# A change to a kernel

A Trainium2 kernel in Tile. Each change is traced through the code before it is run; then its result is given, and at the end why.

## The inputs

From the reference program:

~~~python
D_MODEL = 1024
BATCH = 1
SEQ = 256
DEPTH = 2
CTX_LEN = 256
GRID_W = 64
N_EVEN = (DEPTH + 1) // 2
N_ODD = DEPTH // 2
RMS_EPS = 1e-6
ADA_STD = 0.5 * D_MODEL ** -0.5
A_HEADS = 4
A_DK = 128
A_DV = 128
A_CHUNK = 64
A_WIDTH = A_HEADS * A_DV
B_GROUPS = 4
B_CH = 128
B_CHUNK = 128
B_WIDTH = B_GROUPS * B_CH
MIX_WIDTH = A_WIDTH + B_WIDTH
EVEN_IN = 3 * A_HEADS * A_DK + 2 * A_WIDTH + 2 * B_WIDTH
C_HEADS = 8
C_NOPE = 128
C_ROPE = 64
C_V = 128
C_QRANK = 384
C_KVRANK = 256
C_IN = C_QRANK + C_KVRANK + C_ROPE
Q_BLOCK = 128
ROPE_THETA = 10000.0
ATTN_SCALE = (C_NOPE + C_ROPE) ** -0.5
M_GROUPS = 4
M_PER_GROUP = 8
M_EXPERTS = M_GROUPS * M_PER_GROUP
M_TOPK = 2
M_FF = 512
M_ROWS = 256
kernel_name = 'hybrid_hgrn2_gmlp_mla_hmoe_dit'
_drawn_inputs = setup_inputs
def setup_inputs(seed: int = 0) -> dict:
    key = jax.random.key(seed)
    ks = iter(jax.random.split(key, 32))
    nrm = lambda shape, s: jax.random.normal(next(ks), shape, jnp.float32) * s
    gain = lambda shape: 1.0 + nrm(shape, 0.01)
    D = D_MODEL
    return {
        'x': nrm((BATCH, SEQ, D), 1.0),
        'c': nrm((BATCH, D), 1.0),
        'ctx': nrm((BATCH, CTX_LEN, D), 1.0),
        'c_ctx': nrm((D,), 1.0),
        'ada_w': nrm((DEPTH, D, 6 * D), ADA_STD),
        'ada_b': nrm((DEPTH, 6 * D), 0.01),
        'norm_mix_g': gain((DEPTH, D)),
        'norm_ffn_g': gain((DEPTH, D)),
        'ev_w_in': nrm((N_EVEN, D, EVEN_IN), D ** -0.5),
        'ev_lb_logits': nrm((N_EVEN + 1, A_HEADS * A_DK), 0.1),
        'ev_onorm_g': gain((N_EVEN, A_DV)),
        'ev_sgu_g': gain((N_EVEN, B_WIDTH)),
        'ev_w_s': nrm((N_EVEN, B_GROUPS, B_CHUNK, B_CHUNK), B_CHUNK ** -0.5),
        'ev_b_s': 1.0 + nrm((N_EVEN, B_GROUPS, B_CHUNK), 0.01),
        'ev_w_out': nrm((N_EVEN, MIX_WIDTH, D), MIX_WIDTH ** -0.5),
        'od_w_in': nrm((N_ODD, D, C_IN), D ** -0.5),
        'od_q_norm_g': gain((N_ODD, C_QRANK)),
        'od_w_uq': nrm((N_ODD, C_QRANK, C_HEADS * (C_NOPE + C_ROPE)), C_QRANK ** -0.5),
        'od_kv_norm_g': gain((N_ODD, C_KVRANK)),
        'od_w_ukv': nrm((N_ODD, C_KVRANK, C_HEADS * (C_NOPE + C_V)), C_KVRANK ** -0.5),
        'od_w_out': nrm((N_ODD, C_HEADS * C_V, D), (C_HEADS * C_V) ** -0.5),
        'moe_w_r1': nrm((DEPTH, D, M_GROUPS), D ** -0.5),
        'moe_b_r1': nrm((DEPTH, M_GROUPS), 0.01),
        'moe_w_r2': nrm((DEPTH, M_GROUPS, D, M_PER_GROUP), D ** -0.5),
        'moe_b_r2': nrm((DEPTH, M_GROUPS, M_PER_GROUP), 0.01),
        'moe_w_gu': nrm((DEPTH, M_EXPERTS, D, 2 * M_FF), D ** -0.5),
        'moe_w_dn': nrm((DEPTH, M_EXPERTS, M_FF, D), M_FF ** -0.5),
        'final_g': gain((D,)),
    }
def setup_inputs(seed=0):
    import zlib
    import numpy as np
    out = dict(_drawn_inputs(seed))
    spreads = {}
    factors = {'ctx': 2.858,
     'ada_b': 3.233,
     'norm_mix_g': 6.736,
     'norm_ffn_g': 5.628,
     'ev_lb_logits': 3.142,
     'ev_onorm_g': 8.0,
     'ev_sgu_g': 8.0,
     'ev_b_s': 8.0,
     'od_q_norm_g': 22.312,
     'od_kv_norm_g': 37.821,
     'moe_b_r1': 7.78,
     'moe_b_r2': 8.0,
     'final_g': 38.539}
    for name, (base, spread) in spreads.items():
        noise = np.random.default_rng([zlib.crc32(name.encode()), seed]).standard_normal(out[name].shape)
        drawn = base * np.exp(spread * noise) if base else spread * noise
        out[name] = __import__('jax').numpy.asarray(drawn.astype(out[name].dtype))
    for name, factor in factors.items():
        out[name] = (out[name] * factor).astype(out[name].dtype)
    return out
~~~

## The kernel

This version passes the check below. Parts that the changes do not touch are left out, as marked.

~~~python
from contextlib import ExitStack
import concourse.bass as bass
import concourse.tile as tile
from concourse import mybir
F32 = mybir.dt.float32
BF = mybir.dt.bfloat16
F32R = mybir.dt.float32r
I32 = mybir.dt.int32
AF = mybir.ActivationFunctionType
OP = mybir.AluOpType
AX = mybir.AxisListType
PSUM = bass.MemoryType.PSUM
DRAM = bass.MemoryType.DRAM
D = 1024
EPS = 1e-6
KC = 8
# ... lines 17 to 20 left out
def body(ctx, tc, I, out, dbg=None, stop=None):
    nc = tc.nc
    dbg = dbg or {}
    def open_wxa(l, n):
        wst = ExitStack()
        return wst, [wst.enter_context(tc.tile_pool(name=f"wxa{l}", bufs=n, side="right", reuse_waits="tile"))] * n
    consts = ctx.enter_context(tc.tile_pool(name="consts", bufs=1))
    wpa = ctx.enter_context(tc.tile_pool(name="wpa", bufs=2))
    wpb = ctx.enter_context(tc.tile_pool(name="wpb", bufs=2))
    dram = ctx.enter_context(tc.tile_pool(name="dram", bufs=1, space=DRAM))
    sm = ctx.enter_context(tc.tile_pool(name="sm", bufs=2))
    mm = nc.tensor.matmul
    tp = nc.tensor.transpose
    act = nc.scalar.activation
    V = nc.vector
# ... lines 36 to 39 left out
    xcp = ctx.enter_context(tc.tile_pool(name="xcp", bufs=1, reuse_waits="tile"))
    xx, xctx = consts.tile([128, 2, D], F32, name="xx"), xcp.tile([128, 2, D], F32, name="w")
    xs = [xx[:, 0], xx[:, 1], xctx[:, 0], xctx[:, 1]]
    for t in range(4):
        src = I["x"][0] if t < 2 else I["ctx"][0]
        nc.sync.dma_start(xs[t], src[(t % 2) * 128:(t % 2 + 1) * 128, :])
    iota = consts.tile([128, 128], F32, name="iota")
    nc.gpsimd.iota(iota, pattern=[[1, 128]], base=1, channel_multiplier=0, allow_small_or_imprecise_dtypes=True)
    ident = consts.tile([128, 128], F32, name="ident")
    nc.gpsimd.iota(ident, pattern=[[1, 128]], base=0, channel_multiplier=-1, allow_small_or_imprecise_dtypes=True)
    before = consts.tile([128, 128], BF, name="before")
    V.tensor_scalar(before, ident, 0.0, None, op0=OP.is_gt)
    V.tensor_scalar(ident, ident, 0.0, None, op0=OP.is_equal)
    ones = consts.tile([128, 128], BF, name="ones")
    V.memset(ones, 1.0)
    class Ps:
        def __init__(self, st, name, nacc, nbt, nad=0, ngu=0, ndn=0):
            self.pool = st.enter_context(tc.tile_pool(name=name, bufs=1, space=PSUM, reuse_waits="tile"))
            self.n = {"mm": nacc, "bt": nbt, "ad": nad, "gu": ngu, "dn": ndn}
# ... lines 59 to 65 left out
    def rsqrt(ss, n, inv, base=None):
# ... lines 67 to 69 left out
        if base is None:
# ... lines 71 to 75 left out
        V.tensor_tensor(a, y, y, op=OP.mult)
        V.tensor_tensor(a, a, v, op=OP.mult)
        V.tensor_scalar(a, a, -0.5, 1.5, op0=OP.mult, op1=OP.add)
        V.tensor_tensor(y, y, a, op=OP.mult)
# ... lines 80 to 82 left out
    def rstd_of(t, width, inv, junk=None):
        ss = sm.tile([128, 1], F32, name="ss", bufs=4)
        act(junk_of(width) if junk is None else junk, t, AF.Square, accum_out=ss)
        return rsqrt(ss, 1, inv)
    def split(src, H, L, eng=None):
        act(H, src, AF.Copy)
        (eng or V).tensor_tensor(L, src, H, op=OP.subtract)
    def mm3(out, lh, ll, rh, rl, start, stop):
        mm(out, lh, rh, start=start, stop=False, skip_group_check=True)
        mm(out, lh, rl, start=False, stop=False, skip_group_check=True)
        return mm(out, ll, rh, start=False, stop=stop, skip_group_check=True)
    def bcast_row(pool, src, n, name, eng=nc.scalar, **kw):
        t = pool.tile([128, n], F32, name=name, **kw)
        eng.dma_start(t, bass.AP(tensor=src.tensor, offset=src.offset, ap=[[0, 128], [1, n]]))
        return t
    def spread(dst, rows, Q, tag):
        for c in range(2):
            p = Q(tag, (128, 4, 128))
            for j in range(4):
                mm(p[:, j, :], ident[0:8, 4 * c + j, None].to_broadcast([8, 128]), rows, start=True, stop=True)
            act(dst[:, 512 * c:512 * c + 512], p.rearrange("p j n -> p (j n)"), AF.Copy)
    class Router:
        def __init__(self, l, NT, rs, cp, Q, eng=nc.gpsimd):
            self.l, self.NT, self.Q = l, NT, Q
            self.hs = [None] * NT
            self.mod = None
# ... lines 109 to 112 left out
            eng.dma_start(wr[:, :, 0:4], I["moe_w_r1"][l].rearrange("(p k) g -> p k g", k=KC))
            for g in range(4):
                eng.dma_start(wr[:, :, 8 * g + 8:8 * g + 16], I["moe_w_r2"][l, g].rearrange("(p k) e -> p k e", k=KC))
            b1, b2 = I["moe_b_r1"][l], I["moe_b_r2"][l]
            eng.dma_start(br[:, 0:4], bass.AP(tensor=b1.tensor, offset=b1.offset, ap=[[0, 128], [1, 4]]))
            eng.dma_start(br[:, 8:40], bass.AP(tensor=b2.tensor, offset=b2.offset, ap=[[0, 128], [1, 32]]))
# ... lines 119 to 131 left out
        def fold(self, cp):
            C, l = self.NT // 2, self.l
            col = cp.tile([128, C, 2, KC], F32, name="rcol")
            for c in range(C):
                nc.scalar.dma_start(col[:, c], mod[l, 3:5, c].rearrange("g (p k) -> p g k", k=KC))
# ... lines 137 to 139 left out
            for c in range(C):
# ... lines 141 to 143 left out
                V.tensor_tensor(wA, self.wr, col[:, c, 0, :, None].to_broadcast([128, KC, 40]), op=OP.mult)
                V.tensor_reduce(s1, wA.rearrange("p k e -> p e k"), axis=AX.X, op=OP.add)
                p = self.Q("bt")
                mm(p[:, 0:40], one, s1, start=True, stop=True)
                V.tensor_tensor(bS, p[:, 0:40], self.br, op=OP.add)
                V.tensor_tensor(wA, self.wr, col[:, c, 1, :, None].to_broadcast([128, KC, 40]), op=OP.mult)
                self.wA.append(wA)
                self.bS.append(bS)
        def half(self, t):
            ss = sm.tile([128, 1], F32, name="ss", bufs=4)
            act(junk_of(512), xs[t][:, 0:512], AF.Square, accum_out=ss)
            V.tensor_scalar(self.v0[:, t:t + 1], ss, 1.0 / D, EPS, op0=OP.mult, op1=OP.add)
        def tile(self, t):
            cp, Q, c = self.cp, self.Q, t // 2
            ss = sm.tile([128, 1], F32, name="ss", bufs=4)
            act(junk_of(512), xs[t][:, 512:1024], AF.Square, accum_out=ss)
            rstd = rsqrt(ss, 1, 1.0 / D, self.v0[:, t:t + 1])
            xT = self.hp.tile([128, KC, 128], F32, name=self.hn, bufs=2)
            xv = xs[t].rearrange("t (p k) -> t k p", k=KC)
            for kk in range(2):
                p = Q("bt", (128, 4, 128))
                for k in range(4):
                    tp(p[:, k, :], xv[:, kk * 4 + k, :], ident)
                act(xT[:, kk * 4:kk * 4 + 4, :], p, AF.Copy)
            pl = Q("bt")
            for k in range(KC):
                mm(pl[:, 0:40], xT[:, k, :], self.wA[c][:, k, :], start=k == 0, stop=k == KC - 1)
            V.scalar_tensor_tensor(self.lg[:, t, :], pl[:, 0:40], rstd, self.bS[c], op0=OP.mult, op1=OP.add)
            return rstd
        def rows(self, t, rstd, hs, A=None, S=None):
            self.hs[t] = hs
            if A is None:
# ... lines 176 to 179 left out
                h2 = self.hp.tile([128, D], F32, name=self.hn, bufs=2)
# ... lines 181 to 183 left out
            h2 = self.cp.tile([128, D], F32, name="h2", bufs=2)
# ... lines 185 to 189 left out
        def route(self, t0, t1):
# ... lines 191 to 194 left out
            def first_hot(x, m, name):
# ... lines 196 to 198 left out
                V.tensor_tensor(qf, x, m[:, :, None].to_broadcast(e), op=OP.is_equal)
                V.scalar_tensor_tensor(qf, qf, -16.0, self.io8[:, None, :].to_broadcast(e), op0=OP.mult, op1=OP.add)
                mn = small([5], name + "m").rearrange("p t g -> p (t g)")
                V.tensor_reduce(mn, qf, axis=AX.X, op=OP.min)
                V.tensor_tensor(qf, qf, mn[:, :, None].to_broadcast(e), op=OP.is_equal)
# ... lines 204 to 214 left out
            def chosen(dst, h):
                for i in range(NT):
                    V.tensor_tensor(dst[:, i].rearrange("p (g e) -> p g e", g=4), h[:, i, 1:5, :],
                                    h1[:, i, 0, 0:4, None].to_broadcast([128, 4, 8]), op=OP.mult)
            chosen(Mb[:, ts], hb)
            prk = Q("bt", (128, 4, 32))
            for i in range(NT):
                t = t0 + i
                mm(prk[:, i, :], before, Mb[:, t, :], start=i == 0, stop=t == 0, skip_group_check=True)
                for u in range(t):
                    mm(prk[:, i, :], ones, Mb[:, u, :], start=False, stop=u == t - 1, skip_group_check=True)
# ... lines 226 to 228 left out
            V.tensor_tensor(ge, lg[:, :, 0:4], m1[:, :, 0:1].to_broadcast([128, NT, 4]), op=OP.subtract)
# ... lines 230 to 240 left out
            V.tensor_tensor(w1, w1, gs.to_broadcast([128, NT, 5]), op=OP.mult)
            V.tensor_tensor(w2, w1, w2, op=OP.mult)
            for h, w in ((hb, w1), (h2, w2)):
                src = h1 if h is hb else h2
                V.tensor_tensor(h.rearrange("p t g e -> p (t g) e"), src.rearrange("p t g e -> p (t g) e"),
                                w.rearrange("p t g -> p (t g)")[:, :, None].to_broadcast([128, NT * 5, 8]), op=OP.mult)
            V.tensor_tensor(fl(hw), fl(hb), fl(h2), op=OP.add)
            chosen(self.wsel[:, ts], hw)
        def blocks(self, cp, Q):
            pc = Q("bt")
            for u in range(self.NT):
                mm(pc[:, 0:32], ones, self.Mb[:, u, :], start=u == 0, stop=u == self.NT - 1)
            nbm = cp.tile([128, 256], F32, name="hh", bufs=2).rearrange("p (e i) -> p e i", i=8)
            V.tensor_copy(nbm, pc[:, 0:32, None].to_broadcast([128, 32, 8]))
            V.tensor_tensor(nbm, nbm, self.thr[:, None, :].to_broadcast([128, 32, 8]), op=OP.is_gt)
# ... lines 256 to 259 left out
    mark = {}
    def load(src, pool, eng=nc.sync):
        r = []
        for i in range(src.shape[0] // 512):
            w = pool.tile([128, 4, src.shape[1]], F32, name="w")
            mark["load"] = eng.dma_start(w, src[i * 512:(i + 1) * 512, :].rearrange("(k p) n -> p k n", p=128))
            r.append(w)
        return r
    mod = dram.tile([2, 6, 2, D], F32, name="mod")
    def even_layer(HL, main):
        pst = ExitStack()
        P = Ps(pst, "ps0", 4, 3, 1)
        W_in, W_out = I["ev_w_in"][0], I["ev_w_out"][0]
        rs = main.enter_context(tc.tile_pool(name="rs0", bufs=1, reuse_waits="tile"))
        ast = ExitStack()
        ap = ast.enter_context(tc.tile_pool(name="ada", bufs=1))
        with ExitStack() as st:
            ep = st.enter_context(tc.tile_pool(name="early", bufs=1))
            mp = st.enter_context(tc.tile_pool(name="mix0", bufs=1))
            rst = ExitStack()
            rp = rst.enter_context(tc.tile_pool(name="raw", bufs=5, side="right", reuse_waits="tile"))
            crow = rp.tile([40, 128], F32, name="crow", bufs=1)
            for i, (src, n) in enumerate(((I["c"][0], 8), (I["c_ctx"], 8), (I["norm_mix_g"][0], 8), (I["ada_b"][0, 0:2 * D], 16))):
                nc.scalar.dma_start(crow[8 * i:8 * i + n, :], src.rearrange("(k p) -> k p", p=128))
            cst = ap.tile([128, KC, 32], F32, name="cst")
            V.memset(cst, 0.0)
            pc = P("bt")
            tp(pc[:, 0:40], crow, ident[0:40, 0:40])
            ce = ep.tile([128, 40], F32, name="ce")
            act(ce[:, 0:16], pc[:, 0:16], AF.Exp, scale=-1.0)
            sigmoid_of(ce[:, 0:16])
            V.tensor_tensor(cst[:, :, 0:2], pc[:, 0:16].rearrange("p (c k) -> p k c", c=2),
                            ce[:, 0:16].rearrange("p (c k) -> p k c", c=2), op=OP.mult)
            V.tensor_copy(ce[:, 16:40], pc[:, 16:40])
            gmix, bcol = ce[:, 16:24], ce[:, 24:40]
            sbi = ap.tile([24, 24, 2], F32, name="sbi")
            nc.gpsimd.iota(sbi, pattern=[[1, 24], [0, 2]], base=0, channel_multiplier=-1,
                           allow_small_or_imprecise_dtypes=True)
            V.tensor_scalar(sbi, sbi, 0.0, None, op0=OP.is_equal)
            blk = ep.tile([128, 128], F32, name="blk")
            V.memset(blk, 0.0)
            V.memset(blk[0:64, 0:64], 1.0)
            V.memset(blk[64:128, 64:128], 1.0)
            jp = ep.tile([128, 128], F32, name="jp")
            nc.gpsimd.iota(jp, pattern=[[1, 128]], base=0, channel_multiplier=-1, allow_small_or_imprecise_dtypes=True)
            tri = {}
            for nm, op in (("inc0", OP.is_ge), ("inc1", OP.is_le), ("sfx0", OP.is_lt), ("sfx1", OP.is_gt)):
                tri[nm] = ep.tile([128, 128], F32R if nm[0] == "s" else F32, name=nm)
# ... lines 308 to 352 stand in the diff
            dg = rp.tile([128, 4, 128], F32, name="diag", bufs=1)
# ... lines 354 to 361 stand in the diff
                if k % 2:
                    act(raw[k], p, AF.Copy)
# ... lines 364 to 381 stand in the diff
                                    op0=OP.mult, op1=OP.add)
                    split(raw[k][:, cs_], hH[c][:, k, :], hL[c][:, k, :])
            def tok(a, k, t):
                return a[t // 2][:, k, (t % 2) * 128:(t % 2 + 1) * 128]
            def load_head(h, pool):
                r = []
                for i in range(2):
                    w = pool.tile([128, 4, 4, 128], F32, name="w")
                    for part in range(4):
                        nc.sync.dma_start(w[:, :, part, :],
                                          W_in[i * 512:(i + 1) * 512, part * 512 + h * 128:part * 512 + (h + 1) * 128]
# ... lines 393 to 409 stand in the diff
            def proj(aH, aL, nxt, pre=None):
                w = ahead.pop(0)
                acc = [P("mm") for _ in range(4)]
                for k in range(KC):
                    if pre is not None:
                        pre(k)
                    WH = mp.tile([128, 512], F32R, name="WH", bufs=4)
                    WL = mp.tile([128, 512], F32R, name="WL", bufs=4)
                    split(w[k // 4][:, k % 4, :], WH, WL)
                    for t in range(4):
                        mm3(acc[t], tok(aH, k, t), tok(aL, k, t), WH, WL, k == 0, k == KC - 1)
                    between(k, nxt, pre is not None)
                return acc
            def evac(t, dst, p):
                act(dst, p, AF.Copy) if t % 2 else V.tensor_copy(dst, p)
            ada_ahead()
            acc = proj(hH, hL, lambda: load_head(0, wpa), modulated)
            rst.close()
            gst = ExitStack()
            gp = gst.enter_context(tc.tile_pool(name="gla", bufs=1, side="right", reuse_waits="tile"))
            lb = gp.tile([128, 512], F32, name="lb")
            olb = gp.tile([128, 512], F32, name="olb")
            with tc.issue_after(mark["load"].ins):
                ong = bcast_row(mp, I["ev_onorm_g"][0], 128, "ong", eng=nc.sync)
                l0 = bcast_row(gp, I["ev_lb_logits"][0], 512, "qT", bufs=2, eng=nc.sync)
                l1 = bcast_row(gp, I["ev_lb_logits"][1], 512, "qT", bufs=2, eng=nc.sync)
                sgug = bcast_row(mp, I["ev_sgu_g"][0], 512, "sgug", eng=nc.sync)
                bsr = mp.tile([4, 128], F32, name="bsr")
                nc.sync.dma_start(bsr, I["ev_b_s"][0])
                wsr = gp.tile([128, 4, 128], F32, name="q")
                nc.sync.dma_start(wsr, I["ev_w_s"][0].rearrange("g t s -> t g s"))
                R = Router(0, 4, rs, ap, P, nc.sync)
            sg = mp.tile([128, 4, 512], F32, name="sg")
            for t in range(4):
                evac(t, sg[:, t, :], acc[t])
            for t in range(4):
# ... lines 446 to 450 left out
                nc.gpsimd.tensor_tensor(sv_, sv_, ong[:, None, :].to_broadcast([128, 4, 128]), op=OP.mult)
            pws = P("bt")
            for g in range(4):
                tp(pws[:, g * 128:(g + 1) * 128], wsr[:, g, :], ident)
            wsT = mp.tile([128, 4, 128], F32, name="wsT")
            V.tensor_copy(wsT.rearrange("p g t -> p (g t)"), pws)
            pbs = P("bt")
            tp(pbs[:, 0:4], bsr, ident[0:4, 0:4])
# ... lines 459 to 471 left out
            def head_proj(h, nxt):
                w = ahead.pop(0)
                acc = [P("mm") for _ in range(4)]
                for k in range(KC):
                    WH = mp.tile([128, 512], F32R, name="WH", bufs=4)
                    WL = mp.tile([128, 512], F32R, name="WL", bufs=4)
# ... lines 478 to 488 left out
                pq = P("bt")
                for t in range(4):
                    tp(pq[:, t * 128:(t + 1) * 128], q[:, t, :], ident)
                qT = gp.tile([128, 512], F32, name="qT", bufs=2)
                act(qT, pq, AF.Copy)
                H[h] = (qT, f, v)
            catO = mp.tile([128, 4, 512], F32, name="catO")
            def gla(h):
                qT, f, v = H.pop(h)
# ... lines 498 to 501 left out
                V.tensor_tensor(f8, f8, olb[:, None, hs].to_broadcast([128, 8, 128]), op=OP.mult)
                V.tensor_tensor(f8, f8, lb[:, None, hs].to_broadcast([128, 8, 128]), op=OP.add)
                lf = gp.tile([128, 4, 2, 128], F32, name="lf")
                act(lf.rearrange("p t d n -> p (t d n)"), ff, AF.Ln)
                kk = f
                V.tensor_scalar(ff, ff, -1.0, 1.0, op0=OP.mult, op1=OP.add)
                qd, kd, kt, S, dec = {}, {}, {}, {}, {}
                for d in range(2):
                    pb = P("bt")
# ... lines 511 to 521 left out
                    pk = P("bt")
                    for t in range(4):
                        tp(pk[:, t * 128:(t + 1) * 128], kk[:, t, d, :], ident)
                    V.tensor_tensor(kd[d], kd[d], pk, op=OP.mult)
                    px = P("bt", (128, 4, 128))
                    lH = gp.tile([128, 4, 128], F32R, name="lH")
                    lL = gp.tile([128, 4, 128], F32R, name="lL")
                    act(lH, lf[:, :, d, :], AF.Copy)
# ... lines 530 to 534 left out
                    nc.gpsimd.tensor_tensor(kt[d], kt[d], kk[:, :, d, :], op=OP.mult)
                for d in range(2):
                    psc = P("bt", (128, 4, 128))
# ... lines 538 to 540 left out
                    V.copy_predicated(am[d], tri[f"inc{d}"].bitcast(I32)[:, None, :].to_broadcast([128, 4, 128]), psc)
# ... lines 542 to 545 left out
                for d in range(2):
                    S[d] = gp.tile([128, 7, 128], F32, name=f"S{d}")
                    pd = [P("bt", (128, 4, 128)) for _ in range(2)]
                    for i in range(7):
                        t, hf = order[d][i]
                        sl = slice(64 * hf, 64 * hf + 64)
                        mm(pd[hf][:, i // 2, :], kt[d][sl, t, :], v[sl, t, :], start=True, stop=True)
                    for i in range(7):
                        t, hf = order[d][i]
                        if i == 0:
                            V.tensor_copy(S[d][:, 0, :], pd[hf][:, 0, :])
                        else:
                            V.scalar_tensor_tensor(S[d][:, i, :], S[d][:, i - 1, :], dec[d][:, t * 2 + hf:t * 2 + hf + 1],
                                                   pd[hf][:, i // 2, :], op0=OP.mult, op1=OP.add)
                po = P("bt", (128, 4, 128))
                for t in range(4):
                    mm(po[:, t, :], as_[:, t, :], v[:, t, :], start=t == 0, stop=False, skip_group_check=True)
                for i in range(1, 8):
                    for d in range(2):
                        t, hf = order[d][i]
                        mm(po[64 * hf:64 * hf + 64, t, :], qd[d][:, t * 128 + 64 * hf:t * 128 + 64 * hf + 64],
                           S[d][:, i - 1, :], start=False, stop=i == 7, skip_group_check=True)
# ... lines 568 to 572 left out
                V.tensor_tensor(o2, po, rstd[:, :, None].to_broadcast([128, 4, 128]), op=OP.mult)
                V.tensor_tensor(o2, o2, sg[:, :, hs], op=OP.mult)
                pt = P("bt")
                for t in range(4):
                    tp(pt[:, t * 128:(t + 1) * 128], o2[:, t, :], ident)
                act(catO[:, h, :], pt, AF.Copy)
# ... lines 579 to 595 left out
            head_proj(0, lambda: load_head(1, wpa))
# ... lines 597 to 600 left out
            for h in range(1, 4):
                gla(h - 1)
                head_proj(h, (lambda: load(W_in[:, 3072:3584], wpa)) if h == 3 else (lambda: load_head(h + 1, wpa)))
# ... lines 604 to 607 left out
            acc = proj(hH, hL, lambda: load(W_in[:, 2560:3072], wpa))
# ... lines 609 to 611 left out
            for t in range(4):
# ... lines 613 to 621 left out
                pv = P("bt", (128, 4, 128))
                for g in range(4):
                    mm(pv[:, g, :], wsT[:, g, :], gv[:, g * 128:(g + 1) * 128], start=True, stop=True)
                V.tensor_tensor(sv[:, t].rearrange("p (g c) -> p g c", g=4), pv,
                                bsc[:, :, None].to_broadcast([128, 4, 128]), op=OP.add)
            acc = proj(hH, hL, lambda: load(W_out[:, 0:512], wpa))
# ... lines 628 to 630 left out
            ahead.append(load(W_out[:, 512:1024], wxa[-1]))
            cH += [HL.tile([128, KC, 256], F32R, name=f"hH{c}") for c in range(2)]
            cL += [HL.tile([128, KC, 256], F32R, name=f"hL{c}") for c in range(2)]
            for t in range(4):
# ... lines 635 to 637 left out
                pt = P("bt", (128, 4, 128))
                for g in range(4):
                    tp(pt[:, g, :], gu[:, g * 128:(g + 1) * 128], ident)
                evac(t, sv[:, t].rearrange("p (g c) -> p g c", g=4), pt)
            w = ahead.pop(0)
            acc0 = [P("mm") for _ in range(4)]
            for k in range(KC):
                cat_split(k)
                WH = mp.tile([128, 512], F32R, name="WH", bufs=4)
                WL = mp.tile([128, 512], F32R, name="WL", bufs=4)
                split(w[k // 4][:, k % 4, :], WH, WL)
                for t in range(4):
                    mm3(acc0[t], tok(cH, k, t), tok(cL, k, t), WH, WL, k == 0, k == KC - 1)
                if k in (1, 4) and adaq:
                    ada_next()
        with ExitStack() as st:
            cp = st.enter_context(tc.tile_pool(name="out0", bufs=1, reuse_waits="tile"))
            R.cp = R.hp = cp
            R.hn = "h2T"
            def residual(t, half, p):
                hs = slice(half * 512, (half + 1) * 512)
                if t % 2 == 0:
                    g_ = mod[0, 2, t // 2]
                    gates[half] = cp.tile([128, 512], F32, name="gate", bufs=2)
                    nc.scalar.dma_start(gates[half], bass.AP(tensor=g_.tensor, offset=g_.offset + half * 512,
                                                            ap=[[0, 128], [1, 512]]))
                y = cp.tile([128, 512], F32, name="ymix", bufs=2)
                V.tensor_tensor(y, p, gates[half], op=OP.mult)
                (V if half else nc.gpsimd).tensor_tensor(xs[t][:, hs], xs[t][:, hs], y, op=OP.add)
            gates = {}
            R.fold(cp)
            ada_ahead(wpa)
            for t in range(4):
                residual(t, 0, acc0[t])
            rows, w, WH, WL = {}, ahead[0], [], []
            for t in range(4):
                c = t // 2
                if t % 2 == 0:
                    rows[c] = (bcast_row(cp, mod[0, 4, c], D, "rA"), bcast_row(cp, mod[0, 3, c], D, "rS"))
                acc = P("mm")
                for k in range(KC):
                    if t == 0:
                        WH.append(cp.tile([128, 512], F32R, name=f"WH{k}"))
                        WL.append(cp.tile([128, 512], F32R, name=f"WL{k}"))
                        split(w[k // 4][:, k % 4, :], WH[k], WL[k])
                    mm3(acc, tok(cH, k, t), tok(cL, k, t), WH[k], WL[k], k == 0, k == KC - 1)
# ... lines 684 to 691 stand in the diff
                ada_next()
        ast.close()
        pst.close()
        return wst, wxa, R
    def moe(R, wxa, nwb, out=None):
        l, NT, cm, wsel, nb, nx, hs = R.l, R.NT, R.cm, R.wsel, R.nb, R.nx, R.hs
        with ExitStack() as st:
            mo = st.enter_context(tc.tile_pool(name=f"moe{l}", bufs=1, reuse_waits="tile"))
            Q = Ps(st, f"psm{l}", 0, 1, 3, 2, 2)
            gate = [bcast_row(mo, mod[l, 5, c], D, f"gt{c}", eng=nc.gpsimd) for c in range(NT // 2)]
            if out is not None:
                fgr = mo.tile([8, 128], F32, name="fgr")
                nc.gpsimd.dma_start(fgr, I["final_g"].rearrange("(k p) -> k p", p=128))
            wxb = st.enter_context(tc.tile_pool(name=f"wxb{l}", bufs=nwb, reuse_waits="tile"))
            n_load = 6 * NE
            if l == 0:
                turn = [wpb] * 2 + [wpa] * 2 + wxa + [wxb] * nwb
                turn = [turn[(i - n_load) % len(turn)] for i in range(len(turn))]
            else:
                turn = [wpb] * 2 + [wpa] * 2 + wxa + [xcp] + [wxb] * nwb
            loads = []
            def load_to(n):
                for i in range(len(loads), min(n, n_load)):
                    p, j = divmod(i, 12)
                    e, j, src = (2 * p + j // 4, j % 4, I["moe_w_gu"]) if j < 8 else (2 * p + (j - 8) // 2, j % 2, I["moe_w_dn"])
                    w = turn[i % len(turn)].tile([128, 2, D], F32, name="w")
                    if i >= n_load - 4:
                        c = (i - n_load + 4) // 2
                        v = w.rearrange("p k (h n) -> p (k h) n", h=2)
                        for e in range(2):
                            nc.sync.dma_start(v[:, 2 * e:2 * e + 2],
                                              src[l, NE - 2 + e, j * 256:(j + 1) * 256, c * 512:(c + 1) * 512]
                                              .rearrange("(k p) n -> p k n", p=128))
                        loads.append(v)
                        continue
                    nc.sync.dma_start(w, src[l, e, j * 256:(j + 1) * 256, :].rearrange("(k p) n -> p k n", p=128))
                    loads.append(w)
            def onehots(places, io, name="P", bufs=1):
                a, n = places.shape[2], io.shape[1]
                P = mo.tile([128, NT, a * n], F32R, name=name, bufs=bufs)
                V.tensor_tensor(P.rearrange("p t (a n) -> p t a n", a=a),
                                io[:, None, None, :].to_broadcast([128, NT, a, n]),
                                places[:, :, :, None].to_broadcast([128, NT, a, n]), op=OP.is_equal)
                return P
            def weigh(P, b, weights):
# ... lines 737 to 739 left out
                V.tensor_tensor(Pw.rearrange("p t (a n) -> p t a n", a=a),
                                P[:, :, 128 * b:128 * b + 128].bitcast(F32).rearrange("p t (a n) -> p t a n", a=a),
                                weights[:, :, :, None].to_broadcast([128, NT, a, n]), op=OP.mult)
                return Pw
            def gather(P, xT, q0=0, q1=4):
                n = P.shape[2]
                m = 512 // n
                for cb in range(2 * q0 // m, 2 * q1 // m):
                    px = Q("ad", (128, m, n))
                    for j in range(m):
                        k = cb * m + j
                        for i in range(2 * NT):
                            t, part = divmod(i, 2)
                            mm(px[:, j, :], hs[t][:, part, 128 * k:128 * k + 128], P[:, t, :],
                               start=i == 0, stop=i == 2 * NT - 1)
                    if R.mod is None:
                        if cb % 2:
                            act(xT[:, cb * m:cb * m + m], px, AF.Copy)
# ... lines 758 to 760 left out
                    for j in range(m):
                        k = cb * m + j
                        S, A = [R.mod[:, g, k:k + 1] for g in range(2)]
# ... lines 764 to 767 left out
            def back(Pw):
                pt = Q("bt", (128, 4, 128))
                for t in range(NT):
                    tp(pt[:, t, :], Pw[:, t, :], ident)
                ws = mo.tile([128, 1], F32, name="ws", bufs=2)
                act(junk_of(NT * 128), pt[:, 0:NT, :].rearrange("p t n -> p (t n)"), AF.Copy, accum_out=ws)
                PT = mo.tile([128, NT, 128], F32R, name="PT", bufs=2)
                V.tensor_scalar(PT, pt[:, 0:NT, :], 0.0, None, op0=OP.is_gt)
                return PT, ws
# ... lines 777 to 795 left out
            def turned(h):
                ph = Q("bt", (128, 2, 2, 2, CAP))
                for par in range(2):
                    for j in range(2):
                        tp(ph[:, par, j].rearrange("p c s -> p (c s)"), h[par][:, j * 128:(j + 1) * 128], ident)
                r = []
                for par in range(2):
                    hT = mo.tile([128, 2, 2, CAP], F32, name="hT", bufs=2)
                    act(hT.rearrange("p c j s -> p j c s"), ph[:, par], AF.Copy)
                    r.append(hT)
# ... lines 806 to 817 left out
            def finish(hT, w, PT, ws, fg):
                py = [Q("dn") for _ in range(2)]
                z = [[Q(n) for n in ("gu", "ad")] for _ in range(2)]
                o_ = mo.tile([128, 2, D], F32, name="xT", bufs=1)
# ... lines 822 to 824 left out
                for c in range(2):
                    cs_ = slice(c * 512, (c + 1) * 512)
                    for t in range(2):
                        mm(z[t][c], ident, xs[t][:, cs_], start=True, stop=False, skip_group_check=c == 0)
# ... lines 829 to 832 left out
                    y.append(yy[:, c])
                    V.scalar_tensor_tensor(y[c], py[c], ws, gate[0][:, cs_], op0=OP.mult, op1=OP.mult)
# ... lines 835 to 837 left out
                for c in range(2):
                    cs_ = slice(c * 512, (c + 1) * 512)
                    for t in range(2):
                        if c:
                            mm(z[t][c], PT[:, t, :].bitcast(F32), y[c], start=False, stop=True)
                        else:
                            for part in range(2):
                                mm(z[t][c], PT[:, t, :], y0[:, part], start=False, stop=part == 1, skip_group_check=True)
                    for t in range(2):
# ... lines 847 to 849 left out
                        if c == 0:
                            V.tensor_scalar(v0[:, t:t + 1], ss, 1.0 / D, EPS, op0=OP.mult, op1=OP.add)
                            continue
                        rstd = rsqrt(ss, 1, 1.0 / D, v0[:, t:t + 1])
                        V.tensor_scalar(o[t], o[t], rstd, None, op0=OP.mult)
                        (nc.sync, nc.scalar)[t].dma_start(out[0, t * 128:(t + 1) * 128, :], o[t])
            def settle(hT, w, PT, ws):
                py = [Q("dn") for _ in range(2)]
                ysx = mo.tile([128, 2, 2, 512], F32, name="xT", bufs=1)
                for c in range(2):
# ... lines 860 to 865 left out
                    for i in range(2):
                        y = ys[:, i]
                        V.scalar_tensor_tensor(y, py[c], ws, gate[i][:, cs_], op0=OP.mult, op1=OP.mult)
# ... lines 869 to 876 left out
                        for t in (2 * i, 2 * i + 1):
                            cb = Q("ad")
# ... lines 879 to 881 left out
            def down(hT, wd, ws):
# ... lines 883 to 891 left out
                for c in range(2):
                    act(y[c][:, 0], py[c], AF.Identity, scale=ws)
                    V.scalar_tensor_tensor(y[c][:, 1], py[c], ws, y[c][:, 0], op0=OP.mult, op1=OP.subtract)
                return y
            def combine(pend, n0=0, n1=2 * NT):
                for n in range(n0, n1 if pend else n0):
                    c, t = divmod(n, NT)
                    cb = Q("ad")
# ... lines 900 to 906 left out
            def overflow(n):
# ... lines 908 to 920 left out
                with tc.For_i(0, n, 1):
# ... lines 922 to 938 left out
                    for src, dst in ((cm, cme), (wsel, we)):
                        V.tensor_tensor(tmp, src, oh[:, None, :].to_broadcast([128, NT, 32]), op=OP.mult)
# ... lines 941 to 943 left out
                    def chunk(src, j):
                        w = wpa.tile([128, 2, D], F32, name="w")
                        nc.sync.dma_start(w, src[l][bass.ds(eb, 1), j * 256:(j + 1) * 256, :]
                                          .rearrange("e (k p) n -> p (e k) n", p=128))
                        return w
                    P = onehots(cme, iota, "y0", 2)
                    xT = mo.tile([128, 8, 128], F32, name="y1", bufs=2)
                    gather(P, xT)
                    PT, ws = back(weigh(P, 0, we))
                    h = gate_up_both(xT, lambda j: chunk(I["moe_w_gu"], j))
                    hT = turned(h)
                    y = down(hT, lambda j: [chunk(I["moe_w_dn"], j)] * 2, ws)
# ... lines 956 to 963 left out
            def step(p):
# ... lines 965 to 971 left out
                if more:
                    P = one_hots((p + 1) // 2)
# ... lines 974 to 986 left out
                PT, ws = back(Pw)
                if p < last:
                    pend.append((down(hT, lambda j: (w[8 + j], w[10 + j]), ws), PT))
                elif out is None:
                    settle(hT, w[8:], PT, ws)
                else:
                    finish(hT, w[8:], PT, ws, fg)
            P = one_hots(0)
# ... lines 995 to 1003 left out
            while turn[i % len(turn)] is not wpa:
# ... lines 1005 to 1009 left out
            with tc.manual_schedule(engines=pes):
                for p in range(MID[l] + 1, NP):
                    if p == last and out is not None:
                        fg = mo.tile([128, D], F32, name="y1", bufs=2)
                        spread(fg, fgr, Q, "bt")
                    step(p)
    def odd_layer(HL, main):
        rs = main.enter_context(tc.tile_pool(name="rs1", bufs=1, reuse_waits="tile"))
        with ExitStack() as st:
            lp = st.enter_context(tc.tile_pool(name="mla", bufs=1, reuse_waits="tile"))
            Q = Ps(st, "psa", 4, 4)
            R = Router(1, 2, rs, lp, Q)
            W_in = I["od_w_in"][0]
            wa, wb = load(W_in[:, 0:384], wpa), load(W_in[:, 384:704], wpb)
            cs = lp.tile([128, 2, 2, 128], F32, name="cs")
            nc.gpsimd.dma_start(cs, I["rope"].rearrange("(t p) a n -> p t a n", p=128))
            rows = lp.tile([53, 128], F32, name="mrow")
            nc.gpsimd.dma_start(rows[48:51, :], I["od_q_norm_g"][0].rearrange("(k p) -> k p", p=128))
            nc.gpsimd.dma_start(rows[51:53, :], I["od_kv_norm_g"][0].rearrange("(k p) -> k p", p=128))
            nc.gpsimd.dma_start(rows[0:32, :], mod[1, 0:2].rearrange("g c (k p) -> (g c k) p", p=128))
            for g in range(2):
                nc.gpsimd.dma_start(rows[32 + 8 * g:40 + 8 * g, :], mod[1, 3 + g, 0].rearrange("(k p) -> k p", p=128))
            pm = Q("bt")
            tp(pm[:, 0:53], rows, ident[0:53, 0:53])
            gcol = lp.tile([128, 5], F32, name="gcol")
            V.tensor_copy(gcol, pm[:, 48:53])
            cols = lp.tile([128, 2, 2, KC], F32, name="mcol")
            V.tensor_copy(cols.rearrange("p g c k -> p (g c k)"), pm[:, 0:32])
            R.mod = rs.tile([128, 2, KC], F32, name="rmod")
            V.tensor_copy(R.mod.rearrange("p g k -> p (g k)"), pm[:, 32:48])
# ... lines 1040 to 1053 left out
            with tc.tile_pool(name="inp", bufs=2, reuse_waits="tile") as ip:
# ... lines 1055 to 1117 left out
            with tc.tile_pool(name="att", bufs=1, reuse_waits="tile") as at:
# ... lines 1119 to 1129 left out
                for g in range(4):
# ... lines 1131 to 1158 left out
                    for h in range(2):
# ... lines 1160 to 1173 left out
                        for t in range(2):
# ... lines 1175 to 1182 left out
                            P = at.tile([128, 4, 128], F32, name="P", bufs=2)
# ... lines 1184 to 1197 left out
            with tc.tile_pool(name="rt1", bufs=1, reuse_waits="tile") as R.cp, \
                    tc.tile_pool(name="out1", bufs=1, reuse_waits="tile") as cp:
# ... lines 1200 to 1202 left out
                ws = [load(I["od_w_out"][0][:, half * 512:(half + 1) * 512], (wpa, wpb)[half]) for half in range(2)]
# ... lines 1204 to 1209 left out
                for k in range(KC):
                    kn = kp.tile([128, 2, 512], F32R, name="kn")
                    WH, WL = kn[:, 0], kn[:, 1]
# ... lines 1213 to 1220 left out
                for t in range(2):
                    tq = slice(t * 128, (t + 1) * 128)
                    acc = Q("mm")
                    for k in range(KC):
                        if t == 0:
                            WH.append(cp.tile([128, 512], F32R, name=f"WH{k}"))
                            WL.append(cp.tile([128, 512], F32R, name=f"WL{k}"))
# ... lines 1228 to 1230 left out
                    rstds.append(R.tile(t))
# ... lines 1232 to 1244 left out
    with ExitStack() as main:
        HL = main.enter_context(tc.tile_pool(name="hl1", bufs=1, side="right", reuse_waits="tile"))
        R = odd_layer(HL, main)
# ... lines 1248 to 1253 left out
def rope_table():
    import numpy as np
    half, grid_w, seq = 32, 64, 256
# ... lines 1257 to 1263 left out
def kernel(**inputs):
# ... lines 1265 to 1268 left out
    arrays, I = {}, {}
    for name in _INS + ["rope"]:
        a = rope_table() if name == "rope" else np.ascontiguousarray(inputs[name])
        arrays[f"in_{name}_dram"] = a
        I[name] = nc.dram_tensor(f"in_{name}_dram", a.shape, mybir.dt.from_np(a.dtype), kind="ExternalInput").ap()
# ... lines 1274 to 1279 left out
~~~

## The check

Each version is built for the chip and then run in the instruction-level simulator with its race detector on. The run must end, and the outputs must be finite and agree with the reference within bounds. A version can fail by a data race, a semaphore race, a deadlock, NaN or inf, wrong values, a read of memory that it has not written, or a refusal by the build. The simulator fills memory that was never written with NaN and refuses most reads of bytes that still belong to an earlier tile. Tile gives a tile its slot at its first write; tiles of one tag take their slots in the order in which the code first writes them, while other ready work may be reordered; a deadlock over slots is found when the kernel is built.

## Change 1, to the kernel above

~~~diff
--- before.py
+++ after.py
@@ -308,45 +308,71 @@
                 V.scalar_tensor_tensor(tri[nm], jp, 0.0, blk, op0=op, op1=OP.mult)
             adab = ap.tile([24, 512], F32, name="adab")
             nc.gpsimd.dma_start(adab, I["ada_b"].rearrange("l (c n) -> (l c) n", n=512))
-            gain = ap.tile([128, 3, 2, 128], F32, name="gain")
+            gain = ap.tile([128, 2, 512], F32, name="gain")
             V.memset(gain, 0.0)
-            gains = {(1, 1): 0, (0, 4): 1, (1, 4): 2}
-            for (l, g), i in gains.items():
-                src = I["norm_mix_g" if g == 1 else "norm_ffn_g"][l]
-                for j in range(4):
-                    nc.gpsimd.dma_start(gain[32 * j:32 * j + 2, i], bass.AP(tensor=src.tensor, offset=src.offset + j * 128,
-                                                                            ap=[[0, 2], [512, 2], [1, 128]]))
-            def ada_load(l, c, pool):
-                return load(I["ada_w"][l][:, c * 512:(c + 1) * 512], pool, nc.gpsimd if l and c >= 12 else nc.sync)
-            def ada_chunk(l, c, w, cols=None):
-                g, half = divmod(c, 2)
+            gains = {(1, 0): (64, 0), (0, 2): (0, 0), (1, 2): (0, 1)}
+            for (l, q), (p0, i) in gains.items():
+                src = I["norm_ffn_g" if q else "norm_mix_g"][l]
+                for j in range(2):
+                    nc.gpsimd.dma_start(gain[p0 + 32 * j:p0 + 32 * j + 2, i], bass.AP(tensor=src.tensor, offset=src.offset + j * 512,
+                                                                                      ap=[[0, 2], [1, 512]]))
+            def first_load(u, pool):
+                ws = []
+                for i in range(2):
+                    w = pool.tile([128, 4, 2, 256], F32, name="w")
+                    for g in range(2):
+                        c0 = g * D + 256 * u
+                        mark["load"] = nc.sync.dma_start(w[:, :, g], I["ada_w"][0][i * 512:(i + 1) * 512, c0:c0 + 256]
+                                                         .rearrange("(k p) n -> p k n", p=128))
+                    ws.append(w)
+                return ws
+            def first_unit(w, pc):
                 pa = P("ad")
                 for k in range(KC):
                     for j in range(4):
-                        mm(pa[32 * j:32 * j + 32, 0:128], cst[:, k, :], w[k // 4][:, k % 4, j * 128:(j + 1) * 128],
-                           start=k == 0, stop=cols is not None and k == KC - 1, skip_group_check=True)
-                r = ap.tile([128, 128], F32, name="ada_r", bufs=2)
-                if cols is not None:
-                    act(r, pa[:, 0:128], AF.Copy)
-                    tp(cols[:, c, :], r, ident)
+                        mm(pa[32 * j:32 * j + 32, 0:128], cst[:, k, :], w[k // 4][:, k % 4, j // 2, (j % 2) * 128:(j % 2 + 1) * 128],
+                           start=k == 0, stop=k == KC - 1, skip_group_check=True)
+                r = ap.tile([128, 512], F32, name="ada_r", bufs=1)[:, 0:128]
+                act(r, pa[:, 0:128], AF.Copy)
+                tp(pc, r, ident)
+            def ada_load(l, q, i, pool):
+                ws = []
+                for k in (2 * i, 2 * i + 1):
+                    w = pool.tile([128, 2048], F32, name="w")
+                    mark["load"] = nc.sync.dma_start(w, I["ada_w"][l][k * 128:(k + 1) * 128, q * 2048:(q + 1) * 2048])
+                    ws.append(w)
+                return ws
+            def ada_part(l, q, i, w):
+                if i == 0:
+                    bank[0] = P("ad")
+                pa = bank[0]
+                for kk in range(2):
+                    for j in range(4):
+                        mm(pa[32 * j:32 * j + 32, :], cst[:, 2 * i + kk, :], w[kk][:, j * 512:(j + 1) * 512],
+                           start=i + kk == 0, stop=False, skip_group_check=True)
+                if i < 3:
                     return
                 for j in range(4):
-                    mm(pa[32 * j:32 * j + 2, 0:128], sbi[:, l * 12 + c, :], adab[:, j * 128:(j + 1) * 128],
+                    mm(pa[32 * j:32 * j + 2, :], sbi[:, l * 12 + 4 * q + j, :], adab,
                        start=False, stop=True, skip_group_check=True)
-                if (l, g) in gains:
-                    V.scalar_tensor_tensor(r, pa[:, 0:128], 1.0, gain[:, gains[l, g], half], op0=OP.add, op1=OP.mult)
+                r = ap.tile([128, 512], F32, name="ada_r", bufs=1)
+                if (l, q) in gains:
+                    p0, n = gains[l, q]
+                    V.scalar_tensor_tensor(r[p0:p0 + 64], pa[p0:p0 + 64], 1.0, gain[p0:p0 + 64, n], op0=OP.add, op1=OP.mult)
+                    act(r[64 - p0:128 - p0], pa[64 - p0:128 - p0], AF.Copy)
                 else:
-                    act(r, pa[:, 0:128], AF.Copy)
+                    act(r, pa, AF.Copy)
                 for j in range(4):
-                    nc.gpsimd.dma_start(mod[l, g, :, half * 512 + j * 128:half * 512 + (j + 1) * 128],
-                                        r[32 * j:32 * j + 2, :])
+                    nc.gpsimd.dma_start(mod[l, 2 * q + j // 2, :, (j % 2) * 512:(j % 2 + 1) * 512], r[32 * j:32 * j + 2, :])
+            bank = [None]
             hH = [HL.tile([128, KC, 256], F32R, name=f"hH{c}") for c in range(2)]
             hL = [HL.tile([128, KC, 256], F32R, name=f"hL{c}") for c in range(2)]
-            first, w0 = {}, []
-            for hf in range(2):
-                for g in range(2):
-                    first[2 * g + hf] = ada_load(0, 2 * g + hf, wpb if (hf, g) == (1, 0) else rp)
-                w0 += load(W_in[hf * 512:(hf + 1) * 512, 2048:2560], wpa)
+            w0 = []
+            first = [first_load(0, rp)]
+            w0 += load(W_in[0:512, 2048:2560], wpa)
+            first += [first_load(1, rp), first_load(2, wpb)]
+            w0 += load(W_in[512:1024, 2048:2560], wpa)
+            first.append(first_load(3, rp))
             ahead = [w0]
             raws = [mp.tile([128, 4, 512], F32, name=n) for n in ("sg", "catO")]
             raw = [raws[k // 4][:, k % 4, :] for k in range(KC)]
@@ -354,8 +380,8 @@
             dg0 = rp.tile([128, D], BF, name="sq", bufs=1)
             for t in range(4):
                 V.tensor_scalar(dg[:, t, :], ident, rstd_of(xs[t], D, 1.0 / D, dg0), None, op0=OP.mult)
-            for k in range(KC):
-                p = P("mm")
+            def raw_block(k):
+                p = P("bt")
                 for t in range(4):
                     mm(p[:, t * 128:(t + 1) * 128], xs[t][:, k * 128:(k + 1) * 128], dg[:, t, :],
                        start=True, stop=True)
@@ -364,18 +390,25 @@
                 else:
                     V.tensor_copy(raw[k], p)
             pcol = P("bt", (128, 4, 128))
-            cols = [ep.tile([128, 2, 4, 2], F32, name=f"cols{hf}") for hf in range(2)]
-            def first_cols(hf):
-                for g in range(2):
-                    ada_chunk(0, 2 * g + hf, first[2 * g + hf], pcol)
-                    V.tensor_tensor(cols[hf][:, g], pcol[:, 2 * g + hf].rearrange("p (b x) -> p b x", x=32)[:, :, 0:2],
-                                    bcol[:, g * 8 + hf * 4:g * 8 + hf * 4 + 4, None].to_broadcast([128, 4, 2]), op=OP.add)
-                V.scalar_tensor_tensor(cols[hf][:, 1], cols[hf][:, 1], 1.0,
-                                       gmix[:, 4 * hf:4 * hf + 4, None].to_broadcast([128, 4, 2]), op0=OP.add, op1=OP.mult)
+            cols = [ep.tile([128, 2, 2, 2], F32, name=f"cols{u}") for u in range(4)]
+            bv, gv_ = bcol.rearrange("p (g k) -> p g k", g=2), gmix
+            def first_cols(u):
+                first_unit(first[u], pcol[:, u])
+                V.tensor_tensor(cols[u], pcol[:, u].rearrange("p (g b x) -> p g b x", g=2, x=32)[:, :, :, 0:2],
+                                bv[:, :, 2 * u:2 * u + 2, None].to_broadcast([128, 2, 2, 2]), op=OP.add)
+                V.scalar_tensor_tensor(cols[u][:, 1], cols[u][:, 1], 1.0,
+                                       gv_[:, 2 * u:2 * u + 2, None].to_broadcast([128, 2, 2]), op0=OP.add, op1=OP.mult)
             def modulated(k):
-                if k % 4 == 0:
-                    first_cols(k // 4)
-                co = cols[k // 4][:, :, k % 4]
+                if k == 0:
+                    for i in range(4):
+                        raw_block(i)
+                    first_cols(0)
+                elif k in (2, 4):
+                    raw_block(k + 2)
+                    raw_block(k + 3)
+                if k % 2 == 0 and k < 6:
+                    first_cols(k // 2 + 1)
+                co = cols[k // 2][:, :, k % 2]
                 for c in range(2):
                     cs_ = slice(256 * c, 256 * c + 256)
                     V.tensor_scalar(raw[k][:, cs_], raw[k][:, cs_], co[:, 1, c:c + 1], co[:, 0, c:c + 1],
@@ -393,17 +426,17 @@
                                           .rearrange("(k p) n -> p k n", p=128))
                     r.append(w)
                 return r
-            todo = [(0, c) for c in range(4, 12)] + [(1, c) for c in range(12)]
+            todo = [(l, q, i) for l, q in ((0, 1), (0, 2), (1, 0), (1, 1), (1, 2)) for i in range(4)]
             adaq = []
             def ada_ahead(pool=wpb):
                 if todo:
-                    l, c = todo.pop(0)
-                    adaq.append((l, c, ada_load(l, c, pool)))
+                    t = todo.pop(0)
+                    adaq.append((*t, ada_load(*t, pool)))
             def ada_next():
-                ada_chunk(*adaq.pop(0))
+                ada_part(*adaq.pop(0))
                 ada_ahead()
             def between(k, nxt, first=False):
-                if k in ((4, 6) if first else (1, 4)) and adaq:
+                if k in ((6,) if first else (1, 3, 6)) and adaq:
                     ada_next()
                 if k == 4 and nxt is not None:
                     ahead.append(nxt())
@@ -684,8 +717,9 @@
                 R.half(t)
                 residual(t, 1, acc)
                 rstd = R.tile(t)
-                if t == 3:
+                if t == 2:
                     R.route(0, 3)
+                elif t == 3:
                     R.route(3, 4)
                 R.rows(t, rstd, HL.tile([128, 2, D], F32R, name=("hH0", "hL0", "hH1", "hL1")[t]), *rows[c])
             while adaq:
~~~

### Trace

1. The hunks, in order.
- `gain` goes from [128,3,2,128] to [128,2,512], filled by six gpsimd DMAs at rows `p0+32j`.
- New `first_load`/`first_unit`: four units of 2 groups × 256 columns; tag "w" in `rp`/`wpb`, PSUM "ad", tag `ada_r` now bufs=1 and 2 KiB.
- New `ada_load`/`ada_part`: K split in four parts; one "ad" bank kept in `bank[0]` over four calls; `mod` written in 512-column rows.
- Load order: units 0, 1, 3 in `rp`, unit 2 in `wpb`, `w0` between.
- Raw blocks become `raw_block(k)`, in PSUM "bt" instead of "mm", called from `modulated`.
- `cols` becomes four [128,2,2,2] tiles; `first_cols(u)` is called at k = 0, 0, 2, 4.
- `todo`, `ada_next` and `between` get a new cadence: k=6, else k in (1,3,6).
- `R.route(0, 3)` moves from t=3 to t=2.

2. `gain` indices. In `ada_part`, j sits at rows 32j and holds group `2 * q + j // 2`. Key (1,0) needs group 1, that is j=2,3, rows 64 and 96: p0=64 gives exactly those. Keys (0,2) and (1,2) need group 4, j=0,1, rows 0 and 32: p0=0. Plane 0 is shared by (1,0) at 64..127 and (0,2) at 0..63, so they are disjoint. `"norm_ffn_g" if q else "norm_mix_g"` picks mix for q=0 and ffn for q=2. Source `[[0, 2], [1, 512]]` at j*512 matches a [2,512] destination. The other rows are zero from `V.memset(gain, 0.0)`, so nothing unwritten is read.

3. `first_unit` arithmetic. Tile w[i] holds rows i*512+kk*128+p and columns g*1024+256u+n. With j = 2g+b the operand `w[k // 4][:, k % 4, j // 2, (j % 2) * 128:...]` is group g, block 2u+b. Unit 3, j=3: columns 1024+768+128 = 1920..2047, the end of the scale group. `cst[:, k, :]` is [128,32], k counting 128-row blocks, which agrees. All 128 PSUM rows are written across four quadrants. Each `start` clears only its own quadrant of the bank, as the Trainium skill's PSUM page states, so the four interleaved groups do not erase each other.

4. `first_cols` operands. The transpose puts r row 32j+x into column 32j+x of `pcol[:, u]`; the view `p (g b x)` with g=2, x=32 leaves b=2, and `[:, :, :, 0:2]` is [128,2,2,2]. `bv` is bcol as (g,k), k=8; 2u:2u+2 reaches 6:8 at u=3. Is a three-free-dimension input legal for `tensor_tensor`? The bias has steps 8, 1, 0, which do not merge. The skill's DVE page gives this layout three 3-D patterns, and the SBUF page keeps the partition out of the step pairs, so three free steps fit. One input is in PSUM and one in SBUF, within the one-PSUM-input rule.

5. `modulated` order. k=0: raw 0..3, units 0 and 1. k=2: raw 4, 5, unit 2. k=4: raw 6, 7, unit 3. k=6: nothing new, `k < 6` fails. `co = cols[k // 2][:, :, k % 2]` at k=2,3 uses unit 1 (made at k=0), at 4,5 unit 2 (k=2), at 6,7 unit 3 (k=4). Raw k=4,5 are made at k=2 and 6,7 at k=4. Every read follows its write.

6. PSUM "bt", three slots. Can `pcol`, held from k=0 to k=4, starve the raw blocks? First writes run pc, raw 0..3, pcol, raw 4..7. Each raw tile is drained by ScalarE or VectorE with no dependence on pcol, so two slots rotate while pcol holds one. Later transposes into pcol clear only written-bits, not data, and nothing accumulates there. No cycle.

7. SBUF slots and the sync queue. `rp` has five slots and six "w" tiles: units 0, 1, 3. The sixth waits for `first_unit(0)`, which needs only unit 0's loads, queued earlier. `ada_ahead()` then puts (0,1,0) into `wpb`, waiting for `first_unit(2)`, whose loads precede it on the queue too. `first_unit(2)` waits on nothing queued behind. `load_head(0, wpa)` at k=4 waits for `w0`, last read at k=7; the ada load issued at k=6 sits behind it and is consumed only in a later projection. `mark["load"]` is then that ada load, waiting only on `ada_part(0,1,0)`. No cycle.

8. The held "ad" bank. nad is 1, so does another `P("ad")` come between parts 0 and 3? The last `first_unit` is at k=4, the first `ada_part` at k=6. The printed Router code asks for "bt" only; the MoE opens its own pool after `pst.close()`. `bank[0]` is rewritten only at i=0, after the previous part 3 has drained. Accumulation: `start=i + kk == 0` once per quadrant, 8 K blocks (2i+kk = 0..7), then the bias matmul with `sbi[:, l * 12 + 4 * q + j, :]`; at l=1, q=2, j=3 that is 23, the last of 24. adab row 12l+4q+j holds the same 512 columns as `w[kk][:, j * 512:...]`. N=512 fp32 fills exactly one bank.

9. The evacuation. For p0=64 VectorE takes rows 64..127 and ScalarE `64 - p0:128 - p0` = 0..63; for p0=0 the reverse. The two engines read different quadrants, and same-bank accesses of one tile are ordered in any case. `r` is wholly written; four DMAs read it before the single slot is reused. Destinations: j=2 goes to group 2q+1, columns 0..511, right.

10. Count of parts. `todo` has 5×4 = 20. Lines 478-488, which should hold the heads' `between` calls, are left out. If each head calls it: 1 + 4·3 + 2·3 = 19, and the output loop takes the twentieth at k=1. `R.fold` needs the first eight (layer 0). Any remainder beyond that goes through `while adaq`. `ada_ahead(wpa)` with an empty `todo` does nothing; a [128,2048] tile is 8 KiB like the other "w" tiles.

11. Reuse of `sg` and `catO` as raw: the raw blocks' last readers are the splits at k≤7, before `evac` writes the new `sg`. `dg` lives in `rp`, closed after `proj`, so the later raw blocks still find it.

12. `R.route(0, 3)` at t=2. `R.tile(2)` just before writes `lg[:, 2]`; rows 0..2 exist. `prk` uses Mb[u] with u<t≤2, written by `chosen(Mb[:, ts], hb)`. `route(3, 4)` at t=3 needs Mb 0..2, already there. The first route was already placed before `R.rows(3, ...)`. Lines 191-194 are left out; no printed line of `route` reads `hs`.

13. Space: gain 3072 to 4096 bytes, `ada_r` 1024 to 2048 bytes, about 2 KiB per partition. The total cannot be formed from the printed lines.

14. Weighing. No fault was found. The riskiest new access is the accumulation held in the only "ad" bank over four calls; it closes on `if i == 0: bank[0] = P("ad")` with the last `first_unit` at k=4 before the first part at k=6. What remains open is the 2 KiB of growth and the unprinted lines of `route`. The forecast is a pass.

Verdict before the run: it passes the check (chance of passing: 86 in 100).

### Result

The version passed the check. It also gave the right result on a Trainium2 chip.

## Why change 1 passed

A near version deadlocked:

~~~text
DeadlockException: Deadlock detected!
Tile w_8751 (needed by I-8752, InstDMACopy from kernel.py::761) is waiting for a slot of tag 'w' (without tag= or offset=, a tile's tag is its name) of pool 'xcp' (bufs=1); all of that tag's slots are held by w_74.
Tile mm_398 (needed by I-399, InstMatmult from kernel.py::386) is waiting for a slot of tag 'mm' (without tag= or offset=, a tile's tag is its name) of pool 'ps0' (bufs=4); all of that tag's slots are held by mm_250, mm_251, mm_252, mm_253.
[cut]
~~~

From that version to this one:

~~~diff
--- before.py
+++ after.py
@@ -382,5 +382,5 @@
                 V.tensor_scalar(dg[:, t, :], ident, rstd_of(xs[t], D, 1.0 / D, dg0), None, op0=OP.mult)
             def raw_block(k):
-                p = P("mm")
+                p = P("bt")
                 for t in range(4):
                     mm(p[:, t * 128:(t + 1) * 128], xs[t][:, k * 128:(k + 1) * 128], dg[:, t, :],
~~~

The change moves the raw blocks into `modulated`, which `proj` runs between the accumulating matmuls. `acc = [P("mm") for _ in range(4)]` fills all four "mm" slots of `P = Ps(pst, "ps0", 4, 3, 1)` from k=0 until `evac` after k=7. So `p = P("bt")` in `raw_block` is the line that keeps it right.

The near version has `p = P("mm")` there. At k=0 its blocks 0 to 3 can rotate through before `acc` is first written. At k=2 `raw_block(4)` needs a fifth slot. The message fits this. `mm_398` waits for the matmul at line 386, which by the hunk header below it is the one in `raw_block`. The holders `mm_250` to `mm_253` have consecutive numbers, as the four tiles of `acc` get; raw tiles have matmuls between them, and `mm_398` with `I-399` shows that tiles and instructions share one count. Those can be freed only after k=7, whose matmuls need the later raw blocks. The `xcp` line, with `w_74` likely `xctx`, is likely a consequence.

With "bt", `pcol` holds one of three slots from k=0 to k=4; ScalarE or VectorE empties each raw tile, so two rotate. In the kernel before the change "mm" was safe because all eight blocks were written ahead of `proj`. That a slot is taken at the first write comes from the check's text; that a tile waits while all slots of its tag are held comes from the message. The near version gave no program.

The trace in hindsight. The forecast was right. Step 6 decided it: `pcol` holds one "bt" slot and the raw blocks rotate on two. It did not say that "mm" was full, and step 14 named the "ad" bank as riskiest, while the near version broke on the raw blocks' tag. Recounted: 1 + 12 + 6 = 19 parts in step 10, and growth of 1024 + 1024 bytes in step 13. Step 10 rested on the left-out `head_proj` lines, step 12 on left-out lines of `route`, and step 13 could form no total. The pass settles the space doubt and that these orders build; the chip run gave the right result.

To carry over. When a change moves PSUM work inside a loop whose accumulators stay open, count the slots of the moved tile's tag at a middle trip as well as the first. Where the accumulators hold all the slots of that tag, check that the accumulators' release does not depend on the moved work.
